# A change to a kernel

A Trainium2 kernel in Tile for eight cores. Each change is traced through the code before it is run; then its result is given, and at the end why.

## The inputs

From the reference program:

~~~python
D_MODEL = 1024
BATCH = 1
SEQ = 512
DEPTH = 1
HEAD_DIM = 64
MOBA_HEADS = 8
SB_HEADS = 8
MOBA_WIDTH = MOBA_HEADS * HEAD_DIM
SB_WIDTH = SB_HEADS * HEAD_DIM
MOBA_BLOCK = 256
MOBA_TOPK = 3
MOBA_QCHUNK = 64
SB_QBLOCK = 128
ROPE_THETA = 10000.0
D_FF = 2816
CONV_WIDTH = 3
N_BRANCHES = 2
RMS_EPS = 1e-6
NEG = -1e30
IN_SIZES = (MOBA_WIDTH, MOBA_WIDTH, MOBA_WIDTH, SB_WIDTH, SB_WIDTH, SB_WIDTH, N_BRANCHES * D_MODEL)
IN_COLS = sum(IN_SIZES)
IN_SPLITS = tuple(int(s) for s in np.cumsum(IN_SIZES)[:-1])
kernel_name = "hybrid_moba_stickbreaking_convglu"
_drawn_inputs = setup_float32
def setup_float32(seed: int = 0) -> dict:
    key = jax.random.key(0)
    ks = jax.random.split(key, 14)
    f32 = jnp.float32
    nrm = lambda k, shape, fan: jax.random.normal(k, shape, f32) * (fan ** -0.5)
    return {
        "x": jax.random.normal(ks[0], (BATCH, SEQ, D_MODEL), f32),
        "g_mix": 1.0 + 0.01 * jax.random.normal(ks[1], (DEPTH, D_MODEL), f32),
        "w_in": nrm(ks[2], (DEPTH, D_MODEL, IN_COLS), D_MODEL),
        "b_gate": 0.01 * jax.random.normal(ks[3], (DEPTH, N_BRANCHES * D_MODEL), f32),
        "w_branch_a": nrm(ks[4], (DEPTH, MOBA_WIDTH, D_MODEL), MOBA_WIDTH),
        "w_branch_b": nrm(ks[5], (DEPTH, SB_WIDTH, D_MODEL), SB_WIDTH),
        "w_out": nrm(ks[6], (DEPTH, D_MODEL, D_MODEL), D_MODEL),
        "g_ffn": 1.0 + 0.01 * jax.random.normal(ks[7], (DEPTH, D_MODEL), f32),
        "w_up": nrm(ks[8], (DEPTH, D_MODEL, 2 * D_FF), D_MODEL),
        "conv_w": nrm(ks[9], (DEPTH, CONV_WIDTH, 2 * D_FF), CONV_WIDTH),
        "conv_b": 0.01 * jax.random.normal(ks[10], (DEPTH, 2 * D_FF), f32),
        "w_down": nrm(ks[11], (DEPTH, D_FF, D_MODEL), D_FF),
        "g_final": 1.0 + 0.01 * jax.random.normal(ks[12], (D_MODEL,), f32),
    }
def setup_float32(seed=0):
    import zlib
    import numpy as np
    out = dict(_drawn_inputs(seed))
    spreads = {}
    factors = {'g_mix': 8.0, 'b_gate': 30.934, 'g_ffn': 32.687, 'conv_b': 32.635, 'g_final': 33.324}
    for name, (base, spread) in spreads.items():
        noise = np.random.default_rng([zlib.crc32(name.encode()), seed]).standard_normal(out[name].shape)
        drawn = base * np.exp(spread * noise) if base else spread * noise
        out[name] = __import__('jax').numpy.asarray(drawn.astype(out[name].dtype))
    for name, factor in factors.items():
        out[name] = (out[name] * factor).astype(out[name].dtype)
    return out
def setup_inputs():
    return {k: jnp.asarray(v).astype(jnp.bfloat16) for k, v in setup_float32(0).items()}
~~~

## The kernel

This version passes the check below.

~~~python
import numpy as np
import concourse.bass as bass
from concourse import mybir
BF = mybir.dt.bfloat16
F32 = mybir.dt.float32
F32R = mybir.dt.float32r
ACT = mybir.ActivationFunctionType
OP = mybir.AluOpType
AX = mybir.AxisListType
ENG = mybir.EngineType
NEG = -1e30
C8 = ("core_a", "core_b", "hbm")
CHT = [(0, 128), (128, 128), (256, 96)]
def input_shard_spec():
    return {
        "w_branch_a": (None, None, C8),
        "w_branch_b": (None, None, C8),
        "w_out": (None, None, C8),
        "w_down": (None, C8, None),
    }
def _tables():
    i = np.arange(128)
    ident = np.eye(128)
    mask_qk = np.where(i[None, :] > i[:, None], NEG, 0.0)
    mask_kq = np.where(i[None, :] < i[:, None], NEG, 0.0)
    mask_b = np.where(i[None, :] <= i[:, None], NEG, 0.0)
    tri = np.where(i[:, None] >= i[None, :], -8.0, 0.0)
    comb = (i[:, None] % 16 == i[None, :] % 16).astype(np.float64)
    sel = np.zeros((128, 2, 32))
    for t in range(2):
        sel[i, t, t * 16 + i % 16] = 1.0
    tab = np.concatenate([ident, mask_qk, mask_kq, mask_b, tri, comb, sel.reshape(128, 64)], 1)
    pos = np.arange(512, dtype=np.float32)
    inv = (np.float32(10000.0) ** (-np.arange(32, dtype=np.float32) / np.float32(32))).astype(np.float32)
    ang = pos[:, None] * inv[None, :]
    rope = np.concatenate([np.cos(ang), np.sin(ang)], 1).astype(np.float32)
    rope = rope.reshape(4, 128, 64).transpose(1, 0, 2).reshape(128, 256)
    return tab, np.ascontiguousarray(rope)
def kernel(tc, ins, outs):
    import ml_dtypes
    nc = tc.nc
    G = [list(range(8))]
    x_d = ins["x"][0]
    w_in = ins["w_in"][0]
    w_up = ins["w_up"][0]
    tab_np, rope_np = _tables()
    id_d = nc.inline_tensor(tab_np[:, 0:128].astype(ml_dtypes.bfloat16))
    tab_d = nc.inline_tensor(tab_np[:, 128:].astype(ml_dtypes.bfloat16))
    rope_d = nc.inline_tensor(rope_np)
    with tc.sbuf_pool(name="sb", bufs=1) as sb, tc.sbuf_pool(name="wk", bufs=2) as wk, tc.psum_pool(name="ps", bufs=8) as ps:
        def bank(shape=(128, 512), dt=F32, name="bk"):
            return ps.tile(list(shape), dt, tag="bank", name=name)
        x_sb = sb.tile([128, 4, 1024], BF, name="x_sb")
        identb_t = sb.tile([128, 128], BF, name="identb")
        identb = identb_t[:]
        stg1 = sb.tile([8, 128], BF, name="stg1")
        rope = sb.tile([128, 4, 2, 32], F32, name="rope")
        tab = sb.tile([128, 5, 128], BF, name="tab")
        selb = sb.tile([128, 2, 32], BF, name="selb")
        nc.sync.dma_start(out=x_sb[:, 0, :], in_=x_d[0:128, :])
        nc.scalar.dma_start(out=identb, in_=id_d[:, :])
        nc.scalar.dma_start(out=x_sb[:, 1, :], in_=x_d[128:256, :])
        nc.scalar.dma_start(out=stg1[:], in_=ins["g_mix"][0].rearrange("(k p) -> k p", p=128))
        pid = nc.sync.partition_id()
        pid_p = nc.gpsimd.partition_id()
        wq = sb.tile([128, 8, 6, 64], BF, name="wq")
        w_qkv = w_in[:, 0:3072].rearrange("(k p) (s c) -> p k s c", p=128, c=512)
        def load_wq(k):
            nc.sync.dma_start(out=wq[:, k, :, :], in_=w_qkv[:, k, :, bass.ds(pid * 64, 64)])
        for k in range(8):
            load_wq(k)
        nc.sync.dma_start(out=rope[:].rearrange("p a b c -> p (a b c)"), in_=rope_d[:, :])
        nc.sync.dma_start(out=x_sb[:, 2, :], in_=x_d[256:384, :])
        nc.sync.dma_start(out=x_sb[:, 3, :], in_=x_d[384:512, :])
        nc.sync.dma_start(out=tab[:].rearrange("p a b -> p (a b)"), in_=tab_d[:, 0:640])
        wg = sb.tile([128, 8, 2, 128], BF, name="wg")
        for i in range(2):
            nc.sync.dma_start(
                out=wg[:, :, i, :],
                in_=w_in[:, bass.ds(pid * 128 + 3072 + i * 1024, 128)].rearrange("(k p) c -> p k c", p=128),
            )
        stg = sb.tile([64, 128], BF, name="stg")
        cw2 = ins["conv_w"][0].rearrange("i (v c) -> i v c", v=2)
        cb2 = ins["conv_b"][0].rearrange("(v c) -> v c", v=2)
        def load_stg_a():
            nc.gpsimd.dma_start(out=stg[0:8, :], in_=ins["g_ffn"][0].rearrange("(k p) -> k p", p=128))
            nc.gpsimd.dma_start(out=stg[8:10, :], in_=ins["b_gate"][0].rearrange("(i d) -> i d", i=2)[:, bass.ds(pid_p * 128, 128)])
            for i in range(3):
                nc.gpsimd.dma_start(out=stg[10 + 4 * i:14 + 4 * i, :], in_=cw2[i][:, bass.ds(pid_p * 352, 256)].rearrange("v (j p) -> v j p", p=128))
        def load_stg_b():
            nc.gpsimd.dma_start(out=stg[22:28, 0:96], in_=cw2[:, :, bass.ds(pid_p * 352 + 256, 96)])
            nc.gpsimd.dma_start(out=stg[28:32, :], in_=cb2[:, bass.ds(pid_p * 352, 256)].rearrange("v (j p) -> v j p", p=128))
            nc.gpsimd.dma_start(out=stg[32:34, 0:96], in_=cb2[:, bass.ds(pid_p * 352 + 256, 96)])
        man = tc.manual_schedule(engines={ENG.PE, ENG.Activation, ENG.DVE, ENG.Pool})
        man.__enter__()
        onesb_t = sb.tile([128, 128], BF, name="onesb")
        onesb = onesb_t[:]
        nc.gpsimd.memset(onesb, 1.0)
        nc.gpsimd.memset(stg[:], 0.0)
        wab = sb.tile([128, 8, 128], BF, name="wab")
        nc.sync.dma_start(out=wab[0:64], in_=ins["w_branch_a"][0].rearrange("(r p) c -> p r c", p=64))
        nc.sync.dma_start(out=wab[64:128], in_=ins["w_branch_b"][0].rearrange("(r p) c -> p r c", p=64))
        wo = sb.tile([128, 8, 128], BF, name="wo")
        nc.sync.dma_start(out=selb[:].rearrange("p a b -> p (a b)"), in_=tab_d[:, 640:704])
        nc.sync.dma_start(out=wo[:], in_=ins["w_out"][0].rearrange("(k p) c -> p k c", p=128))
        wu = sb.tile([128, 8, 2, 352], BF, name="wu")
        wu_d = w_up.rearrange("(k p) (v c) -> p k v c", p=128, v=2)
        WU = [(k2, gv) for k2 in range(0, 8, 2) for gv in range(2)]
        def load_wu(eng, p_, pieces):
            for k2, gv in pieces:
                eng.dma_start(out=wu[:, k2:k2 + 2, gv, :], in_=wu_d[:, k2:k2 + 2, gv, bass.ds(p_ * 352, 352)])
        load_wu(nc.sync, pid, WU[0:2])
        wd = sb.tile([128, 3, 1024], BF, name="wd")
        gfin = sb.tile([128, 128], BF, name="gfin")
        mhalf = sb.tile([128, 4], F32, name="mhalf")
        nc.gpsimd.memset(mhalf[:], -0.5)
        mqk, mkq, mb, comb_b = tab[:, 0, :], tab[:, 1, :], tab[:, 2, :], tab[:, 4, :]
        def rsqrt(out, in_, scale):
            p, n = out.shape
            nc.gpsimd.tensor_scalar(out, in_, scale, 1e-6, op0=OP.mult, op1=OP.add)
            nc.gpsimd.tensor_tensor(out, out, mhalf[0:p, 0:n], op=OP.pow)
        qTr = sb.tile([128, 512], F32R, name="qTr")
        kTr = sb.tile([128, 512], F32R, name="kTr")
        vv_t = sb.tile([128, 4, 4, 64], BF, name="vv")
        nc.gpsimd.memset(vv_t[:, :, 1, 0:1], 1.0)
        nc.gpsimd.memset(vv_t[:, :, 2, :], 0.0)
        vflat = vv_t[:].rearrange("p t a d -> p t (a d)")
        vA = lambda t: vflat[:, t, 0:65]
        vB = lambda t: vflat[:, t, 128:256]
        warm = bank(name="warm")
        for i in range(24):
            nc.tensor.matmul(warm[:, 0:128], onesb, onesb, start=True, stop=True)
        identf_t = sb.tile([128, 128], F32, name="identf")
        identf = identf_t[:]
        nc.gpsimd.tensor_copy(identf, identb)
        load_stg_a()
        gmixt = sb.tile([128, 8], F32, name="gmixt")
        gmix = lambda k: gmixt[:, k:k + 1]
        def gmix_load():
            pv1 = bank((128, 8), BF, name="pv1")
            nc.tensor.transpose(pv1[:], stg1[:], identb[0:8, 0:8])
            nc.vector.tensor_copy(gmixt[:], pv1[:])
        ss = sb.tile([128, 4], F32, name="ss")
        rstd = sb.tile([128, 4], F32, name="rstd")
        xT = sb.tile([128, 8, 512], F32R, name="xT")
        wr = sb.tile([128, 8, 384], F32R, name="wr")
        wgr = sb.tile([128, 8, 2, 128], F32R, name="wgr")
        def x_tr(t):
            res = []
            for g in range(2):
                pt = bank((128, 4, 128), BF, name="pt")
                for k in range(4):
                    nc.tensor.transpose(pt[:, k, :], x_sb[:, t, (4 * g + k) * 128:(4 * g + k + 1) * 128], identb)
                res.append(pt)
            return res
        def x_cp(t, pts, g, eng):
            eng(xT[:, 4 * g:4 * g + 4, t * 128:(t + 1) * 128], pts[g][:])
        def x_sq(t):
            junk = wk.tile([128, 1024], BF, name="junk", tag="gs")
            nc.scalar.activation(junk[:], x_sb[:, t, :], ACT.Square, scale=1.0 / 32.0, accum_out=ss[:, t:t + 1])
        def xT_sq(t):
            sq = wk.tile([128, 8, 128], BF, name="sqT", tag="gs")
            x_ = xT[:, :, t * 128:(t + 1) * 128]
            nc.gpsimd.tensor_mul(sq[:], x_, x_)
            return sq
        def xT_ss(t, sq):
            pss = bank((128, 2), F32, name="pss")
            for k in range(8):
                nc.tensor.matmul(pss[:, 0:1], sq[:, k, :], onesb[:, 0:1], start=(k == 0), stop=(k == 7))
            nc.vector.tensor_scalar(ss[:, t:t + 1], pss[:, 0:1], 1.0 / 1024.0, None, op0=OP.mult)
        def w_scale(k):
            w = wq[:, k].rearrange("p s c -> p (s c)")
            nc.vector.tensor_scalar_mul(wr[:, k, :], w, gmix(k))
        pp = {}
        def proj(ts_, k):
            for t in ts_:
                if k == 0:
                    pp[t] = bank(name=f"pp{t}")
                xt = xT[:, k, t * 128:(t + 1) * 128]
                nc.tensor.matmul(pp[t][:, 0:384], xt, wr[:, k, :], start=(k == 0), stop=(k == 7))
        ropes = sb.tile([128, 4, 2, 32], F32, name="ropes")
        def rope_scale(t):
            nc.vector.tensor_scalar_mul(ropes[:, t], rope[:, t], rstd[:, t:t + 1])
        xown = sb.tile([128, 512], BF, name="xown")
        def own_copy():
            nc.gpsimd.tensor_copy(xown[:], xT[:, bass.ds(pid_p, 1), :].rearrange("p a f -> p (a f)"))
        trir_t = sb.tile([128, 3, 128], F32R, name="trir")
        trir, fullr, onesr = trir_t[:, 0, :], trir_t[:, 1, :], trir_t[:, 2, :]
        dmy = sb.tile([128, 1], F32, name="dmy")
        def preload(f):
            nc.scalar.activation(dmy[:], onesb[:, 0:1], f)
        qk = sb.tile([128, 4, 2, 2, 64], F32, name="qk")
        def rope_tile(t):
            p_ = pp[t]
            pa = p_[:, 0:128].rearrange("p (a h d) -> p a h d", a=2, h=2)
            t1 = wk.tile([128, 2, 2, 32], F32, name="t1")
            t2 = wk.tile([128, 2, 2, 32], F32, name="t2")
            c_ = ropes[:, t, 0, :]
            s_ = ropes[:, t, 1, :].unsqueeze(1).broadcast_to([128, 2, 32])
            nc.vector.tensor_mul(t1[:].rearrange("p a h d -> p (a h) d"), p_[:, 0:128].rearrange("p (a d) -> p a d", a=4), c_.unsqueeze(1).broadcast_to([128, 4, 32]))
            nc.vector.scalar_tensor_tensor(t2[:, :, 0, :], pa[:, :, 1, :], -1.0, s_, op0=OP.mult, op1=OP.mult)
            nc.vector.tensor_mul(t2[:, :, 1, :], pa[:, :, 0, :], s_)
            nc.vector.tensor_add(qk[:, t, :, 0, :], t1[:].rearrange("p a h d -> p a (h d)"), t2[:].rearrange("p a h d -> p a (h d)"))
        def rope_act(t):
            rope_actq(t)
            rope_actv(t)
        def rope_actq(t):
            p_ = pp[t]
            nc.scalar.activation(qk[:, t, :, 1, :], p_[:, 192:320].rearrange("p (a d) -> p a d", a=2), ACT.Copy, scale=rstd[:, t:t + 1])
        def rope_actv(t):
            p_ = pp[t]
            nc.scalar.activation(vv_t[:, t, 0::3, :], p_[:, 0:384].rearrange("p (a d) -> p a d", a=6)[:, 2::3, :], ACT.Copy, scale=rstd[:, t:t + 1])
        def qk_transpose(h, mid=lambda: None):
            hs = slice(h * 256, h * 256 + 256)
            pk = bank(name="pk")
            pq = bank(name="pq")
            for j in range(2):
                for a, p_ in ((0, pq), (1, pk)):
                    nc.tensor.transpose(p_[:, j * 128:(j + 1) * 128], qk[:, 2 * h + j, a].rearrange("p b d -> p (b d)"), identf)
                if j == 0:
                    mid()
            cp = nc.scalar.copy if h else nc.vector.tensor_copy
            cp(qTr[:, hs], pq[:, 0:256])
            cp(kTr[:, hs], pk[:, 0:256])
        vcp, acp = nc.vector.tensor_copy, nc.scalar.copy
        xt0 = x_tr(0)
        x_cp(0, xt0, 0, vcp)
        x_cp(0, xt0, 1, acp)
        gmix_load()
        xt1 = x_tr(1)
        w_scale(0)
        x_cp(1, xt1, 0, vcp)
        x_cp(1, xt1, 1, acp)
        x_sq(0)
        x_sq(1)
        rsqrt(rstd[:, 0:2], ss[:, 0:2], 1.0)
        load_stg_b()
        for k in range(8):
            if k:
                w_scale(k)
            proj((0, 1), k)
        rope_scale(0)
        rope_scale(1)
        nc.gpsimd.tensor_scalar(fullr, onesb, -8.0, None, op0=OP.mult)
        nc.gpsimd.tensor_copy(onesr, onesb)
        xt2 = x_tr(2)
        xt3 = x_tr(3)
        nc.gpsimd.tensor_copy(trir, tab[:, 3, :])
        u_sb = [sb.tile([128, 2, 514], BF, name=f"u{j}") for j in range(3)]
        xs = sb.tile([128, 8, 4, 32], BF, name="xs")
        epst = sb.tile([128, 1], F32, name="epst")
        combf = sb.tile([128, 128], F32R, name="combf")
        def late_consts():
            nc.gpsimd.memset(epst[:], 1e-6)
            for j in range(3):
                nc.gpsimd.memset(u_sb[j][:, :, 0:2], 0.0)
            nc.gpsimd.tensor_copy(combf[:], comb_b)
        yT = [sb.tile([128, 256], BF, name=f"yT{h}") for h in range(2)]
        yall = [sb.tile([128, 8, 256], BF, name=f"yall{h}") for h in range(2)]
        mg = [[sb.tile([128, 128], BF, name=f"mg{h}{a}") for a in range(2)] for h in range(2)]
        mall = [sb.tile([128, 8, 256], BF, name=f"mall{h}") for h in range(2)]
        x2 = [[sb.tile([128, 128], BF, name=f"x2_{h}{a}") for a in range(2)] for h in range(2)]
        x2all = [sb.tile([128, 8, 256], BF, name=f"x2all{h}") for h in range(2)]
        sp2 = [sb.tile([128, 2], F32, name=f"sp2_{h}") for h in range(2)]
        sp2all = [sb.tile([128, 8, 2], F32, name=f"sp2all{h}") for h in range(2)]
        part = [x_sb[:, t, :] for t in range(4)]
        recv = [sb.tile([128, 1024], BF, name=f"recv{t}") for t in range(4)]
        fin = [sb.tile([128, 128], BF, name=f"fin{t}") for t in range(4)]
        finall = [sb.tile([128, 1024], BF, name=f"finall{t}") for t in range(4)]
        shared = [a[:] for l in (yall, mall, x2all, sp2all, recv, finall) for a in l]
        cctx = tc.collective(replica_groups=G, shared_outs=shared, sems=21)
        cc = cctx.__enter__()
        sems = list(cc.sems)
        def gather(dst, src):
            sem = sems.pop(0)
            inc = cc.remote_dma_broadcast_einops(dst, src, remote_sem=sem, repeat="R p f -> S p R f")
            cc.wait_inc(sem, inc, acquire=[dst])
        pend = {}
        def gather_pair(key, dst, src):
            first = key not in pend
            sem, inc0, dst0 = (sems.pop(0), 0, []) if first else pend[key]
            inc = inc0 + cc.remote_dma_broadcast_einops(dst, src, remote_sem=sem, repeat="R p f -> S p R f")
            pend[key] = (sem, inc, dst0 + [dst])
            if not first:
                cc.wait_inc(sem, inc, acquire=dst0 + [dst])
        def a2a_pair(key, dst, src):
            first = key not in pend
            sem, inc0, dst0 = (sems.pop(0), 0, []) if first else pend[key]
            inc = inc0 + cc.remote_dma_broadcast_einops(dst, src, remote_sem=sem, rearrange="R (S p) f -> S (R p) f", sizes={"S": 8, "R": 8})
            pend[key] = (sem, inc, dst0 + [dst])
            if not first:
                cc.wait_inc(sem, inc, acquire=dst0 + [dst])
        def a2a(dst, src):
            sem = sems.pop(0)
            inc = cc.remote_dma_broadcast_einops(dst, src, remote_sem=sem, rearrange="R (S p) f -> S (R p) f", sizes={"S": 8, "R": 8})
            cc.wait_inc(sem, inc, acquire=[dst])
        def zblocks(h):
            res = []
            for b0 in range(0, 2 * h + 2, 2):
                pz = bank(name="pz")
                c = 0
                blk = []
                for kt in (b0, b0 + 1):
                    q0 = max(kt * 128, h * 256)
                    w = (h + 1) * 256 - q0
                    blk.append((kt, c, q0, w))
                    c += w
                res.append((pz, blk, c))
            return res
        spl, zb = {}, {}
        HA, HB = slice(0, 64), slice(64, 128)
        def scores(h):
            zb[h] = zblocks(h)
            pSs = [(bank(name="pS"), (2 * h + j + 1) * 128) for j in range(2)]
            mmB = [(pz[:, c:c + w], kTr[HB, kt * 128:(kt + 1) * 128], qTr[HB, q0:q0 + w], c == 0) for (pz, blk, n) in zb[h] for (kt, c, q0, w) in blk]
            mmA = [(pS[:, 0:n], qTr[HA, n - 128:n], kTr[HA, 0:n], True) for (pS, n) in pSs]
            order = []
            while mmB or mmA:
                order += mmB[:1] + mmA[:1]
                del mmB[:1], mmA[:1]
            for out, l_, r_, st in order:
                nc.tensor.matmul(out, l_, r_, start=st, stop=False, skip_group_check=True)
            for (pz, blk, n) in zb[h]:
                for (kt, c, q0, w) in blk:
                    if q0 == kt * 128:
                        nc.tensor.matmul(pz[:, c:c + 128], identb, mb, start=False, stop=True, skip_group_check=True)
            for pS, n in pSs:
                nc.tensor.matmul(pS[:, n - 128:n], identb, mqk, start=False, stop=True, skip_group_check=True)
            return pSs
        def sb_softplus(h):
            for (pz, blk, n) in zb[h]:
                s_ = sb.tile([128, 512], F32R, name=f"sp{h}_{blk[0][0]}")
                nc.scalar.activation(s_[:, 0:n], pz[:, 0:n], ACT.Softplus, scale=0.125)
                for (kt, c, q0, w) in blk:
                    spl[h, kt] = (s_, c, q0, w)
        def moba_max(pSs, j):
            pS, n = pSs[j]
            m = wk.tile([128, 1], F32, name=f"m{j}")
            nc.vector.tensor_reduce(m[:], pS[:, 0:n], axis=AX.X, op=OP.max, negate=True)
            nc.vector.tensor_scalar_mul(m[:], m[:], 0.125)
            return m
        def moba_exp(pSs, j, m):
            pS, n = pSs[j]
            pq = wk.tile([128, 512], BF, name=f"pq{j}")
            nc.scalar.activation(pq[:, 0:n], pS[:, 0:n], ACT.Exp, scale=0.125, bias=m[:])
            return pq, n
        def moba_pT(pq, n, j, eng):
            pt = bank((128, 512), BF, name="pPT")
            for c in range(0, n, 128):
                nc.tensor.transpose(pt[:, c:c + 128], pq[:, c:c + 128], identb)
            pT = wk.tile([128, 512], BF, name=f"pT{j}")
            eng(pT[:, 0:n], pt[:, 0:n])
            return pT
        def att_exp(name, zbl):
            res = []
            for (pz, blk, n) in zbl:
                pT = wk.tile([128, 512], BF, name=name, bufs=3)
                nc.scalar.activation(pT[:, 0:n], pz[:, 0:n], ACT.Exp, scale=0.125)
                res.append((pT, blk))
            return res
        def moba_pv_mm(h, pts):
            pyA = bank((128, 2, 65), name="pyA")
            for j in range(2):
                qt = 2 * h + j
                for kt in range(qt + 1):
                    nc.tensor.matmul(pyA[:, j, :], pts[j][:, kt * 128:(kt + 1) * 128], vA(kt), start=(kt == 0), stop=(kt == qt))
            return pyA
        def moba_norm(pyA):
            rs = wk.tile([128, 2], F32, name="rs")
            yq = wk.tile([128, 2, 64], BF, name="yq")
            nc.vector.reciprocal(rs[:], pyA[:, :, 64])
            for j in range(2):
                nc.vector.tensor_scalar_mul(yq[:, j, :], pyA[:, j, 0:64], rs[:, j:j + 1])
            return yq
        def moba_out(h, yq):
            pyT = bank((64, 256), BF, name="pyT")
            for j in range(2):
                nc.tensor.transpose(pyT[:, j * 128:(j + 1) * 128], yq[:, j, :], identb)
            (nc.vector.tensor_copy if h else nc.scalar.copy)(yT[h][0:64, :], pyT[:])
        def sb_tri(h, which=(0, 1)):
            for (pz, blk, n) in [zb[h][i] for i in which if i < len(zb[h])]:
                for (kt, c, q0, w) in blk:
                    for kt2 in range(kt, 2 * h + 2):
                        s_, c2, q2, w2 = spl[h, kt2]
                        qs = max(q2, q0)
                        nc.tensor.matmul(pz[:, c + qs - q0:c + w], trir if kt2 == kt else fullr, s_[:, c2 + qs - q2:c2 + w2], start=False, stop=(kt2 == 2 * h + 1), skip_group_check=True)
        def sb_pv_mm(h, ats):
            pyB = bank(name="pyB")
            first = True
            for aT, blk in ats:
                for (kt, c, q0, w) in blk:
                    o = q0 - h * 256
                    nc.tensor.matmul(pyB[:, o:256], vB(kt), aT[:, c:c + w], start=first, stop=(kt == 2 * h + 1), skip_group_check=True)
                    first = False
            return pyB
        def sb_pv_out(h, pyB):
            nc.scalar.copy(yT[h][64:128, :], pyB[64:128, 0:256])
        rbc = sb.tile([128, 512], F32, name="rbc")
        tg = sb.tile([128, 2, 512], F32, name="tg")
        bhalf = sb.tile([128, 2], F32, name="bhalf")
        vec = sb.tile([128, 64], F32, name="vec")
        diag = sb.tile([128, 4, 128], F32R, name="diag")
        def diag_prep(ts_):
            for t in ts_:
                nc.gpsimd.tensor_scalar_mul(diag[:, t, :], identf, rstd[:, t:t + 1])
        rbc_ps = []
        def gate_prep(h):
            pbc = bank((128, 256), name="pbc")
            for j in range(2):
                nc.tensor.matmul(pbc[:, j * 128:(j + 1) * 128], onesr, diag[:, 2 * h + j, :], start=True, stop=True)
            nc.scalar.copy(rbc[:, h * 256:h * 256 + 256], pbc[:])
        def vec_mm():
            pv = bank((128, 64), BF, name="pv")
            nc.tensor.transpose(pv[:], stg[:], identb[0:64, 0:64])
            rbc_ps.append(pv)
        def vec_cp():
            nc.vector.tensor_copy(vec[:], rbc_ps.pop(0)[:])
            nc.vector.tensor_scalar_mul(bhalf[:], vec[:, 8:10], 0.5)
        def gate_w0():
            nc.vector.tensor_mul(wgr[:, :, 0, :], wg[:, :, 0, :], gmixt[:].unsqueeze(2).broadcast_to([128, 8, 128]))
        def gate_w1(ks):
            for k in ks:
                nc.vector.tensor_scalar_mul(wgr[:, k, 1, :], wg[:, k, 1, :], gmix(k))
        gs_l, pgs = {}, {}
        def gate_mm(i, h, ks=range(8)):
            hs = slice(h * 256, h * 256 + 256)
            if 0 in ks:
                pgs[i, h] = bank(name="pg")
            pg = pgs[i, h]
            for k in ks:
                nc.tensor.matmul(pg[:, 0:256], wgr[:, k, i, :], xT[:, k, hs], start=(k == 0), stop=(k == 7))
        def gate_mul(i, h):
            gs = gs_l[i, h] = wk.tile([128, 256], F32, name="gsh", bufs=2)
            nc.vector.tensor_mul(gs[:], pgs[i, h][:, 0:256], rbc[:, h * 256:h * 256 + 256])
        def gate_tanh(i, h):
            nc.scalar.activation(tg[:, i, h * 256:h * 256 + 256], gs_l[i, h][:], ACT.Tanh, bias=bhalf[:, i:i + 1], scale=0.5)
        def load_late():
            for k2, gv in WU[2:]:
                nc.gpsimd.memset(wu[0:1, k2, gv, 0:1], 0.0)
            load_wu(nc.sync, pid, WU[2:])
        def load_wd(j):
            c0, n = CHT[j]
            nc.gpsimd.dma_start(out=wd[0:n, j, :], in_=ins["w_down"][0][c0:c0 + n, :])
        def load_last():
            nc.gpsimd.dma_start(out=gfin[:], in_=ins["g_final"].rearrange("(e f) -> e f", e=8).unsqueeze(1).broadcast_to([8, 16, 128]))
        rope_tile(0)
        rope_act(1)
        rope_tile(1)
        rope_actq(0)
        x_cp(2, xt2, 0, acp)
        rope_actv(0)
        x_cp(2, xt2, 1, vcp)
        x_cp(3, xt3, 0, acp)
        preload(ACT.Softplus)
        sq2 = xT_sq(2)
        diag_prep(range(2))
        qk_transpose(0, lambda: proj((2,), 0))
        for k in range(1, 6):
            proj((2,), k)
        gate_w0()
        pS0 = scores(0)
        sb_softplus(0)
        preload(ACT.Exp)
        m0_ = [moba_max(pS0, j) for j in range(2)]
        for k in range(6, 8):
            proj((2,), k)
        proj((3,), 0)
        sb_tri(0)
        for k in range(1, 4):
            proj((3,), k)
        x_cp(3, xt3, 1, vcp)
        xT_ss(2, sq2)
        proj((3,), 4)
        pq0 = [moba_exp(pS0, j, m0_[j]) for j in range(2)]
        aB0 = att_exp("aT", zb[0])
        x_sq(3)
        gate_mm(0, 0, range(1))
        pA0 = [moba_pT(*pq0[0], 0, vcp)]
        gate_mm(0, 0, range(1, 3))
        pA0.append(moba_pT(*pq0[1], 1, vcp))
        gate_w1(range(2))
        gate_mm(0, 0, range(3, 5))
        pyB0 = sb_pv_mm(0, aB0)
        sb_pv_out(0, pyB0)
        pyA0 = moba_pv_mm(0, pA0)
        yq0 = moba_norm(pyA0)
        gate_prep(0)
        gate_mm(0, 0, range(5, 8))
        moba_out(0, yq0)
        rsqrt(rstd[:, 2:4], ss[:, 2:4], 1.0)
        gather(yall[0][:], yT[0][:])
        load_late()
        for k in range(5, 8):
            proj((3,), k)
        gate_w1(range(2, 8))
        rope_act(2)
        rope_act(3)
        rope_scale(2)
        rope_scale(3)
        gate_mul(0, 0)
        vec_mm()
        vec_cp()
        gate_tanh(0, 0)
        rope_tile(2)
        gate_mm(1, 0)
        gate_mul(1, 0)
        gate_tanh(1, 0)
        preload(ACT.Softplus)
        rope_tile(3)
        own_copy()
        late_consts()
        diag_prep(range(2, 4))
        gffn = lambda k: vec[:, k:k + 1]
        def cvec(i, gv, j, n):
            if i < 3:
                c = 10 + 4 * i + 2 * gv + j if j < 2 else 22 + 2 * i + gv
            else:
                c = 28 + 2 * gv + j if j < 2 else 32 + gv
            return vec[0:n, c:c + 1]
        def branch_mm(h):
            pA = bank(name="pA")
            pB = bank(name="pB")
            for r in range(8):
                nc.tensor.matmul(pA[:, 0:256], wab[0:64, r, :], yall[h][0:64, r, :], start=(r == 0), stop=(r == 7))
                nc.tensor.matmul(pB[:, 0:256], wab[64:128, r, :], yall[h][64:128, r, :], start=(r == 0), stop=(r == 7))
            return pA, pB
        def merge(h, pp_):
            pA, pB = pp_
            m0 = wk.tile([128, 256], F32, name="m0")
            m1 = wk.tile([128, 256], F32, name="m1")
            def half(m, p_, i, a):
                cs = slice(a * 128, a * 128 + 128)
                nc.vector.scalar_tensor_tensor(m[:, cs], tg[:, i, h * 256 + a * 128:h * 256 + a * 128 + 128], 1.0, p_[:, cs], op0=OP.add, op1=OP.mult)
            def fin_(a):
                cs = slice(a * 128, a * 128 + 128)
                nc.vector.tensor_add(mg[h][a][:], m0[:, cs], m1[:, cs])
                gather(mall[h][:, :, cs], mg[h][a][:])
            half(m0, pA, 0, 0)
            half(m1, pB, 1, 0)
            half(m0, pA, 0, 1)
            fin_(0)
            half(m1, pB, 1, 1)
            fin_(1)
        def out_mm(h, a):
            po = bank((128, 128), name="po")
            for r in range(8):
                nc.tensor.matmul(po[:], wo[:, r, :], mall[h][:, r, a * 128:a * 128 + 128], start=(r == 0), stop=(r == 7))
            return po
        def out_x2a(h, a, po):
            o = h * 256 + a * 128
            nc.vector.scalar_tensor_tensor(x2[h][a][:], po[:], 0.5, xown[:, o:o + 128], op0=OP.mult, op1=OP.add)
            gather_pair(("x2", h), x2all[h][:, :, a * 128:a * 128 + 128], x2[h][a][:])
        def out_sq(h):
            sqx = sqs[h] = wk.tile([128, 256], BF, name="sqx")
            for a in range(2):
                nc.vector.tensor_mul(sqx[:, a * 128:a * 128 + 128], x2[h][a][:], x2[h][a][:])
        sqs = {}
        def out_x2b(h):
            sqx = sqs[h]
            psq = bank((128, 2), F32, name="psq")
            for j in range(2):
                nc.tensor.matmul(psq[:, j:j + 1], sqx[:, j * 128:(j + 1) * 128], onesb[:, 0:1], start=True, stop=True)
            nc.vector.tensor_scalar(sp2[h][:], psq[:], 1.0 / 1024.0, 1e-6 / 8.0, op0=OP.mult, op1=OP.add)
            gather(sp2all[h][:], sp2[h][:])
        def wu_scale(ks, eng=None):
            for k in ks:
                if eng is nc.scalar:
                    nc.scalar.activation(wu[:, k], wu[:, k], ACT.Copy, scale=gffn(k))
                else:
                    (eng or nc.vector).tensor_scalar_mul(wu[:, k], wu[:, k], gffn(k))
        act = wq[:, 0:4].rearrange("p k s c -> p (k s c)").rearrange("p (j t) -> p j t", j=3)
        dtap = sb.tile([128, 2, 3, 3, 128], BF, name="dtap")
        h2s = {}
        def norm2(h):
            r2 = wk.tile([128, 2], F32, name="r2")
            nc.vector.tensor_reduce(r2[:], sp2all[h][:].rearrange("p r t -> p t r"), axis=AX.X, op=OP.add)
            nc.gpsimd.tensor_tensor(r2[:], r2[:], mhalf[:, 0:2], op=OP.pow)
            return r2
        def norm2d(r2):
            d2 = wk.tile([128, 2, 128], F32R, name="d2")
            for j in range(2):
                nc.vector.tensor_scalar_mul(d2[:, j, :], identf, r2[:, j:j + 1])
            return d2
        def norm2b(h, d2):
            pb2 = bank(name="pb2")
            for j in range(2):
                nc.tensor.matmul(pb2[:, j * 128:(j + 1) * 128], onesr, d2[:, j, :], start=True, stop=True)
            b2 = wk.tile([128, 256], F32, name="b2")
            nc.vector.tensor_copy(b2[:], pb2[:, 0:256])
            h2s[h] = b2
        def xs_copy(h):
            for z in range(2):
                nc.gpsimd.tensor_copy(
                    xs[:, z::2, 2 * h:2 * h + 2, 16 * z:16 * z + 16],
                    x2all[h][:, z::2, :].rearrange("p k (t s c) -> p k t s c", t=2, s=8)[:, :, :, bass.ds(pid_p, 1), :].rearrange("p k t s c -> p k t (s c)"),
                )
        pus = {}
        TAPPE = {(0, 2), (1, 1), (1, 2)}
        def up_mm(h, j, only=None, ks=range(8)):
            c0, n = CHT[j]
            for gv in range(2) if only is None else (only,):
                if 0 in ks:
                    pus[h, j, gv] = bank(name="pu")
                pu = pus[h, j, gv]
                for k in ks:
                    nc.tensor.matmul(pu[0:n, 0:256], wu[:, k, gv, c0:c0 + n], x2all[h][:, k, :], start=(k == 0), stop=(k == 7))
        vs = {}
        pcs = {}
        def taps_prep(gv, j, n):
            for i in range(3):
                nc.gpsimd.tensor_scalar_mul(dtap[0:n, gv, j, i, 0:n], identb[0:n, 0:n], cvec(i, gv, j, n))
        def taps_mm(h, j, gv):
            c0, n = CHT[j]
            o = h * 256
            pc_ = pcs[gv, j] = bank(name="pcv")
            for i in range(3):
                nc.tensor.matmul(pc_[0:n, 0:256], dtap[0:n, gv, j, i, 0:n], u_sb[j][0:n, gv, i + o:i + 256 + o], start=(i == 0), stop=(i == 2))
        def up_ev(h, j, gv):
            c0, n = CHT[j]
            o = h * 256
            u = u_sb[j][0:n, gv, :]
            nc.vector.tensor_mul(u[:, 2 + o:258 + o], pus[h, j, gv][0:n, 0:256], h2s[h][0:n, :])
            if (h, j) == (1, 2) or (gv == 0 and (h, j) in TAPPE):
                return
            v0 = wk.tile([128, 256], F32, name=f"v0_{gv}")
            nc.scalar.activation(v0[0:n], u[:, 2 + o:258 + o], ACT.Identity, scale=cvec(2, gv, j, n), bias=cvec(3, gv, j, n))
            vs[gv, j] = v0
        def up_conv(h, j, gv, tap):
            c0, n = CHT[j]
            o = h * 256
            u = u_sb[j][0:n, gv, :]
            v = wk.tile([128, 256], F32, name=f"v{2 - tap}_{gv}")
            nc.vector.scalar_tensor_tensor(v[0:n], u[:, tap + o:tap + 256 + o], cvec(tap, gv, j, n), vs[gv, j][0:n], op0=OP.mult, op1=OP.add)
            vs[gv, j] = v
        def up_silu(h, j):
            c0, n = CHT[j]
            g_ = vs.get((0, j))
            sg = vs[0, j] = wk.tile([128, 256], F32, name="sg")
            if (h, j) in TAPPE:
                nc.scalar.activation(sg[0:n], pcs[0, j][0:n, 0:256], ACT.Silu, bias=cvec(3, 0, j, n))
            else:
                nc.scalar.activation(sg[0:n], g_[0:n], ACT.Silu)
        def up_act(h, j):
            c0, n = CHT[j]
            o = h * 256
            a_ = act[0:n, j, o:o + 256]
            if (h, j) == (1, 2):
                nc.vector.scalar_tensor_tensor(a_, pcs[1, j][0:n, 0:256], cvec(3, 1, j, n), vs[0, j][0:n], op0=OP.add, op1=OP.mult)
            else:
                (nc.vector if (h, j) == (0, 2) else nc.gpsimd).tensor_mul(a_, vs[0, j][0:n], vs[1, j][0:n])
        pd = {}
        pd3 = []
        def down(t, js, dhs=(0, 1)):
            for j in js:
                c0, n = CHT[j]
                for dh in dhs:
                    if j == 0:
                        pd[t, dh] = bank(name="pd")
                    nc.tensor.matmul(pd[t, dh][:], act[0:n, j, t * 128:(t + 1) * 128], wd[0:n, j, dh * 512:(dh + 1) * 512], start=(j == 0), stop=(j == 2))
        def down_out(t):
            (nc.scalar.copy if t < 2 else nc.vector.tensor_copy)(part[t][:, 0:512], pd[t, 0][:])
            nc.scalar.copy(part[t][:, 512:1024], pd[t, 1][:])
            a2a(recv[t][:], part[t])
        def down_out3(dh):
            cs = dh * 512
            if dh == 0:
                nc.scalar.copy(part[3][:, cs:cs + 512], pd[3, dh][:])
            else:
                for q in range(2):
                    o = cs + q * 256
                    (nc.scalar.copy if q == 0 else nc.vector.tensor_copy)(part[3][:, o:o + 256], pd3[q][:, 0:256])
                    a2a_pair("p3", recv[3][:, o:o + 256], part[3][:, o:o + 256])
                return
            a2a(recv[3][:, cs:cs + 512], part[3][:, cs:cs + 512])
        pfs, frs = {}, {}
        def final_xs(t):
            pf = pfs[t] = bank((128, 128), name="pf")
            for e in range(8):
                o = 32 * (e // 2)
                nc.tensor.matmul(pf[o:o + 32, :], xs[:, e, t, :], identb, start=(e % 2 == 0), stop=False, skip_group_check=True, tile_position=(0, o))
        def final_mm(t):
            pf = pfs[t]
            for e in range(8):
                o = 32 * (e // 2)
                nc.tensor.matmul(pf[o:o + 32, :], selb[:, e % 2, :], recv[t][:, e * 128:(e + 1) * 128], start=False, stop=(e % 2 == 1), skip_group_check=True, tile_position=(0, o))
        def final_sq(t):
            fs = wk.tile([128, 1], F32R, name="fs")
            junk2 = wk.tile([128, 128], BF, name="junk2")
            with nc.allow_low_precision(reason="sum of squares rounded to the matmul's f32r"):
                nc.scalar.activation(junk2[:], pfs[t][:], ACT.Square, scale=1.0 / 32.0, accum_out=fs[:])
            frs[t] = fs
        def final_norm(t):
            pc = bank((128, 1), name="pc")
            nc.tensor.matmul(pc[:], combf[:], frs[t][:], start=True, stop=True)
            fr = wk.tile([128, 1], F32, name="fr")
            if t < 2:
                nc.vector.tensor_scalar(fr[:], pc[:], 1e-6, None, op0=OP.add)
                nc.gpsimd.tensor_tensor(fr[:], fr[:], mhalf[:, 0:1], op=OP.pow)
            else:
                nc.scalar.activation(fr[:], pc[:], ACT.Sqrt, bias=epst[:])
                nc.vector.reciprocal(fr[:], fr[:])
            frs[t] = fr
        def final_out(t):
            nc.vector.scalar_tensor_tensor(fin[t][:], pfs[t][:], frs[t][:, 0:1], gfin[:], op0=OP.mult, op1=OP.mult)
            for a in range(2 if t >= 2 else 1):
                sem = sems.pop(0)
                dst = finall[t][:, a * 512:a * 512 + 512] if t >= 2 else finall[t][:]
                src = fin[t][a * 64:a * 64 + 64, :] if t >= 2 else fin[t][:]
                inc = cc.remote_dma_broadcast_einops(dst, src, remote_sem=sem, repeat="R (e p) f -> S (R p) (e f)", sizes={"e": 4 if t >= 2 else 8})
                cc.wait_inc(sem, inc, acquire=[dst])
        def conv2(h, j):
            if (h, j) not in TAPPE:
                up_conv(h, j, 0, 1)
            up_conv(h, j, 1, 1)
            if (h, j) not in TAPPE:
                up_conv(h, j, 0, 0)
            up_silu(h, j)
            up_conv(h, j, 1, 0)
            up_act(h, j)
        gate_mm(0, 1, range(6))
        pb0 = branch_mm(0)
        merge(0, pb0)
        load_wd(2)
        load_wd(0)
        qk_transpose(1)
        gate_prep(1)
        gate_mm(0, 1, range(6, 8))
        gate_mm(1, 1, range(5))
        wu_scale((0,))
        wu_scale((2,))
        gate_mul(0, 1)
        wu_scale((4,), nc.gpsimd)
        nc.gpsimd.memset(xs[:], 0.0)
        pS1 = scores(1)
        sb_softplus(1)
        preload(ACT.Exp)
        m1_ = [moba_max(pS1, j) for j in range(2)]
        pq1 = [moba_exp(pS1, j, m1_[j]) for j in range(2)]
        gate_mm(1, 1, range(5, 8))
        po = out_mm(0, 0)
        out_x2a(0, 0, po)
        wu_scale((1,))
        po = out_mm(0, 1)
        out_x2a(0, 1, po)
        out_sq(0)
        gate_mul(1, 1)
        wu_scale((3,))
        sb_tri(1, (0,))
        out_x2b(0)
        sb_tri(1, (1,))
        wu_scale((5, 6))
        r20 = norm2(0)
        load_wd(1)
        load_last()
        taps_prep(0, 2, 96)
        pA1 = [moba_pT(*pq1[j], j, vcp) for j in range(2)]
        aB1 = att_exp("aT", zb[1])
        wu_scale((7,), nc.scalar)
        pyB1 = sb_pv_mm(1, aB1)
        sb_pv_out(1, pyB1)
        gate_tanh(0, 1)
        up_mm(0, 0, 0)
        d20 = norm2d(r20)
        pyA1 = moba_pv_mm(1, pA1)
        yq1 = moba_norm(pyA1)
        norm2b(0, d20)
        up_mm(0, 0, 1, range(4))
        moba_out(1, yq1)
        up_ev(0, 0, 0)
        gather(yall[1][:], yT[1][:])
        up_mm(0, 0, 1, range(4, 8))
        up_ev(0, 0, 1)
        gate_tanh(1, 1)
        preload(ACT.Silu)
        up_mm(0, 1)
        xs_copy(0)
        conv2(0, 0)
        up_ev(0, 1, 0)
        up_ev(0, 1, 1)
        pb1 = branch_mm(1)
        merge(1, pb1)
        taps_prep(0, 1, 128)
        up_mm(0, 2)
        conv2(0, 1)
        down(0, (0,), (0,))
        po = out_mm(1, 0)
        out_x2a(1, 0, po)
        up_ev(0, 2, 0)
        down(0, (0,), (1,))
        po = out_mm(1, 1)
        out_x2a(1, 1, po)
        up_ev(0, 2, 1)
        out_sq(1)
        down(1, (0,))
        taps_mm(0, 2, 0)
        down(0, (1,))
        up_conv(0, 2, 1, 1)
        up_silu(0, 2)
        out_x2b(1)
        up_conv(0, 2, 1, 0)
        up_act(0, 2)
        r21 = norm2(1)
        d21 = norm2d(r21)
        down(1, (1,))
        up_mm(1, 0, 0)
        down(0, (2,))
        down(1, (2,))
        down_out(0)
        down_out(1)
        up_mm(1, 0, 1, range(2))
        norm2b(1, d21)
        xs_copy(1)
        taps_prep(1, 2, 96)
        up_ev(1, 0, 0)
        up_mm(1, 0, 1, range(2, 8))
        up_ev(1, 0, 1)
        up_conv(1, 0, 0, 1)
        up_conv(1, 0, 1, 1)
        up_mm(1, 1, 0)
        up_ev(1, 1, 0)
        final_xs(0)
        final_xs(1)
        final_mm(0)
        final_sq(0)
        final_mm(1)
        final_sq(1)
        up_conv(1, 0, 0, 0)
        up_silu(1, 0)
        up_conv(1, 0, 1, 0)
        up_act(1, 0)
        up_mm(1, 1, 1)
        up_ev(1, 1, 1)
        taps_mm(1, 1, 0)
        final_norm(0)
        final_norm(1)
        up_conv(1, 1, 1, 1)
        up_silu(1, 1)
        final_out(0)
        up_conv(1, 1, 1, 0)
        up_act(1, 1)
        up_mm(1, 2, 0)
        up_ev(1, 2, 0)
        final_out(1)
        up_mm(1, 2, 1)
        up_ev(1, 2, 1)
        down(2, (0,), (0,))
        taps_mm(1, 2, 0)
        up_silu(1, 2)
        preload(ACT.Sqrt)
        down(2, (0,), (1,))
        taps_mm(1, 2, 1)
        up_act(1, 2)
        down(2, (1,))
        down(3, (0,), (0,))
        down(2, (2,))
        down_out(2)
        down(3, (1, 2), (0,))
        down_out3(0)
        for q in range(2):
            pd3.append(bank(name="pd"))
            for j in range(3):
                n = CHT[j][1]
                o = 512 + q * 256
                nc.tensor.matmul(pd3[q][:, 0:256], act[0:n, j, 384:512], wd[0:n, j, o:o + 256], start=(j == 0), stop=(j == 2))
        down_out3(1)
        for t in (2, 3):
            final_xs(t)
        for t in (2, 3):
            final_mm(t)
            final_sq(t)
            final_norm(t)
            final_out(t)
        man.__exit__(None, None, None)
        cctx.__exit__(None, None, None)
        for t in range(4):
            for c in ((0, 512), (512, 1024)) if t >= 2 else ((0, 1024),):
                nc.sync.dma_start(out=outs[0][0][t * 128:(t + 1) * 128, c[0]:c[1]], in_=finall[t][:, c[0]:c[1]])
~~~

## The check

Each version is built for the chip and then run in the instruction-level simulator with its race detector on. The run must end, and the outputs must be finite and agree with the reference within bounds. A version can fail by a data race, a semaphore race, a deadlock, NaN or inf, wrong values, a read of memory that it has not written, or a refusal by the build. The simulator fills memory that was never written with NaN and refuses most reads of bytes that still belong to an earlier tile. Tile gives a tile its slot at its first write; tiles of one tag take their slots in the order in which the code first writes them, while other ready work may be reordered; a deadlock over slots is found when the kernel is built.

## Change 1, to the kernel above

~~~diff
--- before.py
+++ after.py
@@ -595,7 +595,7 @@
                     x2all[h][:, z::2, :].rearrange("p k (t s c) -> p k t s c", t=2, s=8)[:, :, :, bass.ds(pid_p, 1), :].rearrange("p k t s c -> p k t (s c)"),
                 )
         pus = {}
-        TAPPE = {(0, 2), (1, 1), (1, 2)}
+        TAPPE = {(0, 2), (1, 2)}
         def up_mm(h, j, only=None, ks=range(8)):
             c0, n = CHT[j]
             for gv in range(2) if only is None else (only,):
@@ -630,7 +630,8 @@
             o = h * 256
             u = u_sb[j][0:n, gv, :]
             v = wk.tile([128, 256], F32, name=f"v{2 - tap}_{gv}")
-            nc.vector.scalar_tensor_tensor(v[0:n], u[:, tap + o:tap + 256 + o], cvec(tap, gv, j, n), vs[gv, j][0:n], op0=OP.mult, op1=OP.add)
+            eng = nc.gpsimd if (h, j, gv) == (1, 1, 0) else nc.vector
+            eng.scalar_tensor_tensor(v[0:n], u[:, tap + o:tap + 256 + o], cvec(tap, gv, j, n), vs[gv, j][0:n], op0=OP.mult, op1=OP.add)
             vs[gv, j] = v
         def up_silu(h, j):
             c0, n = CHT[j]
@@ -647,7 +648,7 @@
             if (h, j) == (1, 2):
                 nc.vector.scalar_tensor_tensor(a_, pcs[1, j][0:n, 0:256], cvec(3, 1, j, n), vs[0, j][0:n], op0=OP.add, op1=OP.mult)
             else:
-                (nc.vector if (h, j) == (0, 2) else nc.gpsimd).tensor_mul(a_, vs[0, j][0:n], vs[1, j][0:n])
+                (nc.vector if (h, j) in ((0, 2), (1, 0)) else nc.gpsimd).tensor_mul(a_, vs[0, j][0:n], vs[1, j][0:n])
         pd = {}
         pd3 = []
         def down(t, js, dhs=(0, 1)):
@@ -779,7 +780,6 @@
         up_ev(0, 1, 1)
         pb1 = branch_mm(1)
         merge(1, pb1)
-        taps_prep(0, 1, 128)
         up_mm(0, 2)
         conv2(0, 1)
         down(0, (0,), (0,))
@@ -818,6 +818,8 @@
         up_conv(1, 0, 1, 1)
         up_mm(1, 1, 0)
         up_ev(1, 1, 0)
+        up_conv(1, 1, 0, 1)
+        up_conv(1, 1, 0, 0)
         final_xs(0)
         final_xs(1)
         final_mm(0)
@@ -827,10 +829,9 @@
         up_conv(1, 0, 0, 0)
         up_silu(1, 0)
         up_conv(1, 0, 1, 0)
-        up_act(1, 0)
         up_mm(1, 1, 1)
         up_ev(1, 1, 1)
-        taps_mm(1, 1, 0)
+        up_act(1, 0)
         final_norm(0)
         final_norm(1)
         up_conv(1, 1, 1, 1)
~~~

### Trace

1. Hunks, in order.
   - `TAPPE` loses (1,1).
   - `up_conv` picks `nc.gpsimd` for (h, j, gv) = (1,1,0); tags v1_0 and v2_0 are touched.
   - `up_act` for (1,0) moves from Pool to DVE and writes `act[0:128, 0, 256:512]`.
   - `taps_prep(0, 1, 128)` goes; it wrote `dtap[:, 0, 1]`.
   - `up_conv(1,1,0,1)` and `(1,1,0,0)` are inserted after `up_ev(1, 1, 0)`.
   - `up_act(1, 0)` moves behind `up_ev(1, 1, 1)`, and `taps_mm(1, 1, 0)` goes, with one "bank" tile.

2. Does anything still read the removed `dtap` or `pcs[0, 1]`? The remaining calls are `taps_mm(0, 2, 0)`, `taps_mm(1, 2, 0)` and `taps_mm(1, 2, 1)`, fed by `taps_prep(0, 2, 96)` and `taps_prep(1, 2, 96)`. `up_silu(1, 1)` takes the else arm now that (1,1) is out of `TAPPE`, so `pcs[0, 1]` has no reader.

3. Is `vs[0, 1]` the right tile at each use? After `conv2(0, 1)` it holds the old sg. `up_ev(1, 1, 0)` no longer returns early: it writes a v0_0 tile and sets `vs[gv, j] = v0`. Tap 1 reads v0_0 and sets v1_0; tap 0 reads that and sets v2_0. `up_silu` fetches `g_ = vs.get((0, j))` before overwriting the key, so Silu reads v2_0. The names chain correctly.

4. Values: tap 2 and the bias come from `scale=cvec(2...)`, `bias=cvec(3...)`. For j=1, gv=0, tap 1 is column 10+4+1 = 15 and tap 0 column 11, the rows `load_stg_a` filled. At o=256, tap 1 reads u columns 257..512 and tap 0 reads 256..511. Columns 256, 257 come from `up_ev(0, 1, 0)` (2..257), the rest from `up_ev(1, 1, 0)` (258..513). The former matmul summed the same three products and added the bias in Silu, so the result agrees apart from rounding.

5. Slots, two per tag.
   - v0_0: (0,0), (0,1), (1,0), (1,1). The fourth needs the slot of (0,1), last read in `conv2(0, 1)`.
   - v1_0: the fourth, written by Pool, needs the slot of (0,1), read by its tap 0.
   - v2_0 is now (0,0), (0,1), (1,1), (1,0). The third waits on Silu(0,0) and the fourth on Silu(0,1), both far earlier.
   - sg: (1,1) takes the slot of (0,2), freed by the DVE `up_act(0, 2)`; (1,2) takes that of (1,0), freed by the moved `up_act(1, 0)`, earlier in DVE order than its needs.
   No slot waits on something later in a queue.

6. Banks, counted as strict rotation of eight: pd10, pd11, pcv, psq, pu100, pu101, pb2, pu110, pf0, pf1, pu111, pc0, pc1, pu120, pu121, pd20, pcv02, pd21, pcv12. pf0 waits for pd10, released by `down_out(1)`. pc1 waits for pu100, pd20 for pu110, pcv02 for pf0 (`final_out(0)`, ahead of `up_ev(1, 2, 0)` on DVE), pd21 for pf1 (`final_out(1)`). Later, pf3 waits for pd20, freed by `down_out(2)`. Every release depends on earlier PE work only.

7. Could the moved DVE act form a cycle? It waits for Silu(1,0) on ACT, which follows `final_sq(0)` and `final_sq(1)`; those need `recv` from the issued a2a and PE's `final_mm`. The DVE feed, `up_conv(1, 0, 0, 0)`, is ahead of it. PE's `up_mm(1, 1, 1)` does not need the act. The first consumer is `down(2, (0,), (0,))`, later. No cycle forms.

8. Pool side: the new pair waits for `up_ev(1, 1, 0)` on DVE and its ACT v0, both needing only PE's `up_mm(1, 1, 0)`. `final_norm`'s pow follows in Pool's queue and is merely delayed. The tap 1 to tap 0 dependence is a tracked tile on identical partitions.

9. Operand legality: the Trainium skill says GpSimd cannot touch PSUM. Here v, u, `vec` and v0 are all SBUF, and dtypes are fp32/bf16 as on DVE. Whether Pool accepts `scalar_tensor_tensor` the Trainium skill does not say; Pool already runs `tensor_scalar_mul` with a per-partition scalar and two-input `tensor_tensor`. The DVE act has two SBUF inputs starting at partition 0, one quadrant. This residue cannot be turned into a finding from the printed lines.

10. No fault was met. The riskiest access is the Pool read of v0_0 and write of v2_0 ahead of (1,0)'s; step 5's slot count and `vs[gv, j] = v` close it. A pass is forecast, with the Pool instruction's acceptance as the remaining doubt.

Verdict before the run: it passes the check (chance of passing: 83 in 100).

### Result

The version was refused by the build.

~~~text
ValueError: I-994: Engine Pool is invalid for TensorScalarPtr instruction. Must be DVE. A scalar_tensor_tensor runs only on the Vector engine (DVE), and the compiler refuses the program. Use nc.vector.scalar_tensor_tensor
~~~

## Trying a fix

The build says that a `scalar_tensor_tensor` was put on Pool, while this form of TensorScalarPtr runs only on DVE. The changed line `eng = nc.gpsimd if (h, j, gv) == (1, 1, 0) else nc.vector` does that, and the inserted calls `up_conv(1, 1, 0, 1)` and `up_conv(1, 1, 0, 0)` both take its Pool arm. Step 9 named the doubt but cleared it by other instructions, `tensor_scalar_mul` and `tensor_tensor`, which do not establish this one. The repair has to form u times the tap plus the previous v with instructions that Pool accepts. Choosing `nc.vector` would build too, but would undo the move to Pool; a product into v followed by an add in place keeps it. No other printed line issues `scalar_tensor_tensor` on Pool; the rest are on `nc.vector`.

~~~diff
--- before.py
+++ after.py
@@ -631,6 +631,9 @@
             u = u_sb[j][0:n, gv, :]
             v = wk.tile([128, 256], F32, name=f"v{2 - tap}_{gv}")
-            eng = nc.gpsimd if (h, j, gv) == (1, 1, 0) else nc.vector
-            eng.scalar_tensor_tensor(v[0:n], u[:, tap + o:tap + 256 + o], cvec(tap, gv, j, n), vs[gv, j][0:n], op0=OP.mult, op1=OP.add)
+            if (h, j, gv) == (1, 1, 0):
+                nc.gpsimd.tensor_scalar_mul(v[0:n], u[:, tap + o:tap + 256 + o], cvec(tap, gv, j, n))
+                nc.gpsimd.tensor_tensor(v[0:n], v[0:n], vs[gv, j][0:n], op=OP.add)
+            else:
+                nc.vector.scalar_tensor_tensor(v[0:n], u[:, tap + o:tap + 256 + o], cvec(tap, gv, j, n), vs[gv, j][0:n], op0=OP.mult, op1=OP.add)
             vs[gv, j] = v
         def up_silu(h, j):
~~~

Pool already runs `tensor_scalar_mul` with a `cvec` scalar in `taps_prep` and an in-place `tensor_tensor` in `rsqrt`, so both forms should build. The product stays in fp32 and n is 128 for both, so values differ only by rounding. No tile or tag is added, and the slots keep their order. Two more Pool instructions stand ahead of `final_norm`, but they wait only for earlier DVE, ACT and Pool work. A hidden ordering fault is the remaining risk. Chance of passing: 90 in 100.

The patched version was refused by the build.

~~~text
(Matmult: I-1059)Source Kernel "test_kernel:timed_kernel"File "kernel.py",line 698 [INTERNAL_ERROR] [NCC_IXCG864] ISA check failed - Please open a support ticket at https:/issues/new. You may also be able to obtain more information using the 'XLA_IR_DEBUG' and 'XLA_HLO_DEBUG' environment variables.
~~~

### A second try, on top of the first

The first fault is gone: the Pool refusal no longer shows, and an ISA check on a Matmult now does. Counted from the diff's numbers plus the three added lines, line 698 is the `combf` matmul in `final_norm`. It is float32r with one moving column, and change 1 left it as written. The message names no field. What changed is its surroundings: `taps_mm(1, 1, 0)` stood before it, waited for DVE's `up_ev(1, 1, 0)` and took a bank. In strict rotation pc1 now inherits pu100's bank. A repair can supply an encoding without that form. A bf16 matmul with one column is already built in `xT_ss`; `comb_b` holds only ones and zeros, exact in bf16.

~~~diff
--- before.py
+++ after.py
@@ -250,10 +250,8 @@
         xs = sb.tile([128, 8, 4, 32], BF, name="xs")
         epst = sb.tile([128, 1], F32, name="epst")
-        combf = sb.tile([128, 128], F32R, name="combf")
         def late_consts():
             nc.gpsimd.memset(epst[:], 1e-6)
             for j in range(3):
                 nc.gpsimd.memset(u_sb[j][:, :, 0:2], 0.0)
-            nc.gpsimd.tensor_copy(combf[:], comb_b)
         yT = [sb.tile([128, 256], BF, name=f"yT{h}") for h in range(2)]
         yall = [sb.tile([128, 8, 256], BF, name=f"yall{h}") for h in range(2)]
@@ -689,12 +687,13 @@
                 nc.tensor.matmul(pf[o:o + 32, :], selb[:, e % 2, :], recv[t][:, e * 128:(e + 1) * 128], start=False, stop=(e % 2 == 1), skip_group_check=True, tile_position=(0, o))
         def final_sq(t):
-            fs = wk.tile([128, 1], F32R, name="fs")
+            fs = wk.tile([128, 1], F32, name="fs")
+            fsb = wk.tile([128, 1], BF, name="fsb")
             junk2 = wk.tile([128, 128], BF, name="junk2")
-            with nc.allow_low_precision(reason="sum of squares rounded to the matmul's f32r"):
-                nc.scalar.activation(junk2[:], pfs[t][:], ACT.Square, scale=1.0 / 32.0, accum_out=fs[:])
-            frs[t] = fs
+            nc.scalar.activation(junk2[:], pfs[t][:], ACT.Square, scale=1.0 / 32.0, accum_out=fs[:])
+            nc.scalar.copy(fsb[:], fs[:])
+            frs[t] = fsb
         def final_norm(t):
             pc = bank((128, 1), name="pc")
-            nc.tensor.matmul(pc[:], combf[:], frs[t][:], start=True, stop=True)
+            nc.tensor.matmul(pc[:], comb_b, frs[t][:], start=True, stop=True)
             fr = wk.tile([128, 1], F32, name="fr")
             if t < 2:
~~~

The refused float32r form is gone, and bf16 with one column is built elsewhere. Each sum is rounded once to bf16, at most about 0.4 per cent; eight are added and the root halves the error, which is small beside the bf16 output. Dropping `combf` frees more space than the tile `fsb` takes. The field behind the ISA message is not printed, so another refused matmul, or a fault hidden until now, is the main risk. Chance of passing: 72 in 100.

The patched version passed the check.

The run confirms that the check accepts the two Pool instructions in place of `scalar_tensor_tensor`, and the bf16 matmul in `final_norm`. It does not show which condition the ISA check tested, and the shared wait stays a guess; the patched version was not run on a chip. The patch cures both refusals. It gives up float32r for these sums and adds one ACT copy per tile. The hunks of the last try were not tested apart.

## Why change 1 failed

The case turns on a rule that the message states and the kernel did not test before: `scalar_tensor_tensor` belongs to the Vector engine. Until the change, `up_conv` called it on `nc.vector`, and that tile's first branch was summed on PE by `taps_mm(1, 1, 0)`.

The second refusal gives an observation and no rule. A float32r matmul with one moving column, accepted in the passing kernel, was refused in the version with change 1 and the first patch. With `comb_b` and a bf16 column it built. The runs do not tell whether the dtype, the waits or the bank decided, so the reason why the neighbouring edits mattered stays open.

On a chip. The build refuses this version, so no program exists and nothing reaches a chip.

The trace in hindsight. Step 9 went wrong. It left the acceptance of `scalar_tensor_tensor` open and supported the operand with Pool's `tensor_scalar_mul` and two-input `tensor_tensor`. Those are different instructions: this one takes two tensors and a scalar, here a per-partition one.

The printed code offered a warning. In the passing kernel every `scalar_tensor_tensor`, in `rope_tile`, `merge`, `out_x2a`, `up_conv`, `up_act` and `final_out`, is on `nc.vector`, while Pool's arithmetic is `tensor_scalar`, `tensor_scalar_mul`, `tensor_tensor` and `tensor_mul`. The new pairing had no precedent. That does not prove the rule, but it should have made this the riskiest new access; step 10 named a slot question instead and kept the instruction's acceptance only as the remaining doubt.

Step 8 is too narrow where it says "needing only": `up_ev(1, 1, 0)` also reads `h2s[1]` from `norm2b(1, d21)`, which comes earlier, so no cycle follows. The patched version keeps the Pool placement and passes, which agrees with steps 3 and 5. The refusal in `final_norm` could not be read from the trace: its line is the same before and after the change.

To carry over. When a change moves an operation to another engine, check that this exact instruction is accepted there: `scalar_tensor_tensor` is refused on Pool, while the same sum written as `tensor_scalar_mul` and then `tensor_tensor` is accepted. A first refusal by the build can hide a second.
